# A change to a kernel

A Trainium2 kernel in raw Bass. Each change is traced through the code before it is run; then its result is given, and at the end why.

## The inputs

From the reference program:

~~~python
D_MODEL = 1024
BATCH = 1
SEQ = 512
DEPTH = 1
D_MIX = D_MODEL
GDN_HEADS = 4
GDN_DK = 128
GDN_DV = 128
GDN_CONV = 4
GDN_CHUNK = 64
NSA_HEADS = 8
NSA_KV = 2
NSA_DH = 64
CMP_BLOCK = 32
CMP_STRIDE = 16
CMP_HIDDEN = 128
SEL_BLOCK = 64
SEL_TOPK = 16
WINDOW = 512
SEL_QCHUNK = 32
WIN_QBLOCK = 128
ROPE_THETA = 500000.0
ROPE_DIM = NSA_DH // 4
D_FF = 2816
EPS = 1e-6
NEG = -1e30
BIG = 1e30
W_GDN_QKV = GDN_HEADS * (2 * GDN_DK + GDN_DV)
W_GDN_Z = GDN_HEADS * GDN_DV
W_GDN_A = GDN_HEADS
W_GDN_B = GDN_HEADS
W_NSA_Q = NSA_HEADS * NSA_DH
W_NSA_KV = 2 * NSA_KV * NSA_DH
W_NSA_GATE = 3 * NSA_HEADS
D_IN = W_GDN_QKV + W_GDN_Z + W_GDN_A + W_GDN_B + W_NSA_Q + 3 * W_NSA_KV + W_NSA_GATE
kernel_name = "hybrid_gdn_nsa_macaron_block"
_drawn_inputs = setup_inputs
def setup_inputs(seed: int = 0) -> dict:
    key = jax.random.key(seed)
    ks = jax.random.split(key, 24)
    f32 = jnp.float32
    def nrm(k, shape, scale):
        return jax.random.normal(k, shape, f32) * scale
    def gain(k, shape):
        return 1.0 + 0.02 * jax.random.normal(k, shape, f32)
    dt = jnp.exp(jax.random.uniform(ks[9], (DEPTH, GDN_HEADS), f32) * (jnp.log(0.1) - jnp.log(0.001)) + jnp.log(0.001))
    return {
        "x": jax.random.normal(ks[0], (BATCH, SEQ, D_MODEL), f32),
        "ffn1_norm": gain(ks[1], (DEPTH, D_MODEL)),
        "ffn1_w_gate": nrm(ks[2], (DEPTH, D_MODEL, D_FF), D_MODEL ** -0.5),
        "ffn1_w_up": nrm(ks[3], (DEPTH, D_MODEL, D_FF), D_MODEL ** -0.5),
        "ffn1_w_down": nrm(ks[4], (DEPTH, D_FF, D_MODEL), D_FF ** -0.5),
        "mix_norm": gain(ks[5], (DEPTH, D_MODEL)),
        "w_in": nrm(ks[6], (DEPTH, D_MODEL, D_IN), D_MODEL ** -0.5),
        "gdn_conv_w": nrm(ks[7], (DEPTH, GDN_CONV, W_GDN_QKV), GDN_CONV ** -0.5),
        "gdn_a_log": jnp.log(jax.random.uniform(ks[8], (DEPTH, GDN_HEADS), f32, 1.0, 16.0)),
        "gdn_dt_bias": dt + jnp.log(-jnp.expm1(-dt)),
        "gdn_out_norm": gain(ks[10], (DEPTH, GDN_DV)),
        "cmp_pe_k": nrm(ks[11], (DEPTH, CMP_BLOCK, NSA_DH), 0.1),
        "cmp_w1_k": nrm(ks[12], (DEPTH, CMP_BLOCK * NSA_DH, CMP_HIDDEN), (CMP_BLOCK * NSA_DH) ** -0.5),
        "cmp_w2_k": nrm(ks[13], (DEPTH, CMP_HIDDEN, NSA_DH), CMP_HIDDEN ** -0.5),
        "cmp_pe_v": nrm(ks[14], (DEPTH, CMP_BLOCK, NSA_DH), 0.1),
        "cmp_w1_v": nrm(ks[15], (DEPTH, CMP_BLOCK * NSA_DH, CMP_HIDDEN), (CMP_BLOCK * NSA_DH) ** -0.5),
        "cmp_w2_v": nrm(ks[16], (DEPTH, CMP_HIDDEN, NSA_DH), CMP_HIDDEN ** -0.5),
        "w_out": nrm(ks[17], (DEPTH, D_MIX, D_MODEL), D_MIX ** -0.5),
        "ffn2_norm": gain(ks[18], (DEPTH, D_MODEL)),
        "ffn2_w_gate": nrm(ks[19], (DEPTH, D_MODEL, D_FF), D_MODEL ** -0.5),
        "ffn2_w_up": nrm(ks[20], (DEPTH, D_MODEL, D_FF), D_MODEL ** -0.5),
        "ffn2_w_down": nrm(ks[21], (DEPTH, D_FF, D_MODEL), D_FF ** -0.5),
        "final_norm": gain(ks[22], (D_MODEL,)),
    }
def setup_inputs(seed=0):
    import zlib
    import numpy as np
    out = dict(_drawn_inputs(seed))
    spreads = {}
    factors = {'ffn1_norm': 5.504,
     'mix_norm': 3.997,
     'gdn_out_norm': 6.431,
     'cmp_pe_k': 8.0,
     'cmp_pe_v': 25.089,
     'ffn2_norm': 7.949,
     'final_norm': 7.972}
    for name, (base, spread) in spreads.items():
        noise = np.random.default_rng([zlib.crc32(name.encode()), seed]).standard_normal(out[name].shape)
        drawn = base * np.exp(spread * noise) if base else spread * noise
        out[name] = __import__('jax').numpy.asarray(drawn.astype(out[name].dtype))
    for name, factor in factors.items():
        out[name] = (out[name] * factor).astype(out[name].dtype)
    return out
~~~

## The kernel

This version passes the check below. Parts that the changes do not touch are left out, as marked.

~~~python
from collections import namedtuple
from contextlib import ExitStack
import concourse.bass as bass
from concourse import mybir
from concourse.alu_op_type import AluOpType as ALU
ACT = mybir.ActivationFunctionType
F32 = mybir.dt.float32
F32R = mybir.dt.float32r
BF16 = mybir.dt.bfloat16
AX_X = mybir.AxisListType.X
P = 128
SEQ = 512
D_MODEL = 1024
# ... lines 14 to 20 left out
GDN_HEADS, GDN_DK, CONV_TAPS, CHUNK = 4, 128, 4, 64
NSA_HEADS, NSA_KV, NSA_DH = 8, 2, 64
HPG = NSA_HEADS // NSA_KV
CMP_BLOCK, CMP_STRIDE, CMP_HIDDEN = 32, 16, 128
N_CMP = (SEQ - CMP_BLOCK) // CMP_STRIDE + 1
CMP_PAD = 32
# ... lines 27 to 35 left out
def columns(widths):
    at, out = 0, {}
# ... lines 38 to 47 left out
SLOT = 16 * P
HALF = 8 * P
PARTS = (8, 8, 6)
# ... lines 51 to 59 left out
CMP_STEPS = 4
# ... lines 61 to 73 left out
    for part, tiles in enumerate(PARTS):
# ... lines 75 to 83 left out
def down_pieces(part):
    out, at, half_at = [], sum(PARTS[:part]), 0
    for half, tiles in enumerate(HALVES):
# ... lines 87 to 117 left out
BACK = (["vn0"], ["s0"], ["vn1"], ["s1", "o"])
def gdn_rounds():
    out = []
    for p in range(PAIRS):
        t0, t1 = 2 * p, 2 * p + 1
        rounds = [[(p, "g_arg"), (p, "rb"), (p, "kk")], [], [(p, "c1")]]
        for l in range(1, 6):
            rounds += [[(p, "y%d" % l)], [(p, "t%d" % l), (p, "u%d" % l)] if l < 5 else [(p, "u5")]]
        rounds += [[(t0, "uu"), (t1, "uu")], [(p, "w0"), (p, "w1")]]
        if p == 0:
            rounds[1] += [(p, "kq"), (t0, "k_tok")]
            rounds.insert(2, [(t1, "k_tok"), (t0, "v_tok")])
            rounds[3] += [(t1, "v_tok")]
        else:
# ... lines 132 to 139 stand in the diff
                rounds[r] = rounds[r] + jobs
        out += rounds
    back = [[(TT - 2, n) for n in r] for r in BACK] + [[(TT - 1, n) for n in r] for r in BACK]
    return out + back
# ... lines 144 to 150 stand in the diff
NPAIR = TT * 2 * HPG
T_LAG, PV_LAG = 3, 4
NSLOT = NPAIR + PV_LAG + 1
# ... lines 154 to 159 left out
ZO_SLOT = {10 + h: h for h in range(GDN_HEADS)}
# ... lines 161 to 202 left out
def build(nc, dram, out):
    with ExitStack() as ctx:
        def sb(name, cols, dt=F32, side=None, stack=ctx):
            return stack.enter_context(nc.sbuf_tensor(name, [P, cols], dt, side=side) if side
                                       else nc.sbuf_tensor(name, [P, cols], dt))
        def sem(name):
            return ctx.enter_context(nc.semaphore(name))
# ... lines 210 to 214 left out
        ident_bf = sb("ident_bf", P, BF16)
        neg_causal_bf = sb("neg_causal_bf", P, BF16)
        zero_bf = sb("zero_bf", P, BF16)
# ... lines 218 to 246 left out
        B = {}
# ... lines 248 to 262 left out
        cv = right("cv", 2 * SEQ)[:, :].rearrange("p (b t) -> p b t", b=2)
        vnew = right("vnew", SEQ)[:, :].rearrange("p (h t) -> p h t", h=GDN_HEADS)
        for n in ("lt", "uinv", "tinv", "cm1"):
            B[n] = overlay(n)
        state = right("state", SEQ)[:, :].rearrange("p (h t) -> p h t", h=GDN_HEADS)
        state_dec = right("state_dec", SEQ)[:, :].rearrange("p (h t) -> p h t", h=GDN_HEADS)
# ... lines 269 to 274 left out
        kbg2 = pair_of("kbg2")
        vb2 = pair_of("vb2")
        for n, home in (("decay", h_raw[:, 0, :]), ("qk", h_raw[:, 1, :]), ("cm0", sq_sum[:, :])):
            B[n] = home.rearrange("p (h t) -> p h t", h=GDN_HEADS)
        kdec2 = sq
# ... lines 280 to 287 left out
        c_next = h_raw.rearrange("p b t -> p (b t)")
        kqv = sb("kqv", 12 * SEQ)[:, :].rearrange("p (t s) -> p t s", s=SEQ)
        nq_rot = sb("nq_rot", HPG * SEQ)[:, :].rearrange("p (t s) -> p t s", s=SEQ)
# ... lines 291 to 304 stand in the diff
        l2rms, l2r, gcl = sb("l2rms", 32), sb("l2r", 32), sb("gcl", 32)
        ea = sb("ea", 4)
        small_feat = z[:, 3, :]
# ... lines 308 to 310 left out
        sums = sb("sums", 2 * TT * NSA_HEADS)
        rsum = sb("rsum", 2 * NPAIR)
        fgate = sb("fgate", 2 * NPAIR)
        cmp_max, cmp_sum, cmp_f = sb("cmp_max", 32), sb("cmp_sum", 32), sb("cmp_f", 32)
# ... lines 315 to 324 stand in the diff
            a, b = KEPT_AT[name]
            return consts[:, a:b]
        def param(name):
            a, b = PARAM_AT[name]
            return params[:, a:b]
        ident, tri, ones = const("ident"), const("tri"), const("ones")[:, 0:1]
        norm_w = param("norms").rearrange("p (m k) -> p m k", k=KT)
        conv_w = param("conv_w").rearrange("p (t j) -> p t j", j=CONV_TAPS)
        def other_half(c):
            return slice((1 - c) * CHUNK, (2 - c) * CHUNK)
        def over(col, n):
            return col.unsqueeze(2).to_broadcast([P, col.shape[1], n])
        def per_head(m, heads=GDN_HEADS):
            return m.unsqueeze(1).to_broadcast([P, heads, m.shape[1]])
        def h4(bank):
            return banks[bank][:, :].rearrange("p (h t) -> p h t", h=4)
# ... lines 341 to 353 left out
        consts_bf = sem("consts_bf")
# ... lines 355 to 419 left out
        half_lo = sem("half_lo")
        half_done = sem("half_done")
# ... lines 422 to 428 stand in the diff
        kcvc_mm = sem("kcvc_mm")
        kc_ready = sem("kc_ready")
# ... lines 431 to 433 left out
        cum_mm = sem("cum_mm")
# ... lines 435 to 455 left out
        job_done = sem("job_done")
        neg_g_ready = sem("neg_g_ready")
# ... lines 458 to 470 stand in the diff
        y_copied = sem("y_copied")
        usb_ready = sem("usb_ready")
        wsb_ready = sem("wsb_ready")
        vnew_ready = sem("vnew_ready")
        sdec_ready = sem("sdec_ready")
        state_ready = sem("state_ready")
        o_ready = sem("o_ready")
        o_sq = sem("o_sq")
# ... lines 479 to 497 left out
        def act_square(act, m, k):
# ... lines 499 to 501 left out
            act.activation(sq[:, k % 2, :], x[:, k, :], ACT.Square).then_inc(sq_ready, 1)
        def act_head_square(act, c):
            act.wait_ge(x_landed[c], 16)
            act.activation(SQ_HEAD[c], x[:, 2 * c:2 * c + 2, :], ACT.Square).then_inc(head_sq, 1)
        def dve_head_sum(dve, c):
# ... lines 507 to 509 left out
            dve.tensor_tensor(sq, sq, SQ_HEAD[c], ALU.add).then_inc(head_sum, 1)
        def dve_head_fold(dve):
            dve.wait_ge(head_sum, 3)
            dve.tensor_tensor(sq_sum[:, :], sq[:, 0, :], sq[:, 1, :], ALU.add).then_inc(head_sum, 1)
# ... lines 514 to 555 left out
        def act_r(act, m):
            act.wait_ge(bc_ready, m + 1)
            act.activation(r_sb, banks[7][:, :], ACT.Copy).then_inc(r_ready, 1)
# ... lines 559 to 569 left out
        def act_hb(act, f, b):
# ... lines 571 to 573 left out
            act.activation(hb_hi[:, b], HB_RAW[b], ACT.Copy).then_inc(hb_hi_ready, 1)
# ... lines 575 to 725 left out
        def pe_down(pe, st):
# ... lines 727 to 729 left out
            if st.at < 2:
                pe.wait_ge(post_done, 5 * (st.n - 1 + st.at))
# ... lines 732 to 788 left out
        def dve_last(dve):
            st = FFN[1][-1]
            def add(half, ab):
# ... lines 792 to 818 left out
        def act_last(act):
            st = FFN[1][-1]
            act.activation(root_first, eps_col, ACT.Sqrt)
            def square(half, ab):
# ... lines 823 to 825 left out
                act.activation(sq[:, ab, t], x[:, 2 * st.at + ab, t], ACT.Square).then_inc(last_sq, 1)
            def root(half):
                act.wait_ge(last_ss, half + 1)
                act.activation(rms[:, 2 * half:2 * half + 2], spare_bank(half)[:, 0:2], ACT.Sqrt,
                               scale=1.0 / D_MODEL, bias=eps_col).then_inc(last_rms, 1)
# ... lines 831 to 1043 left out
        def pool_sums(pool, m):
            pool_clear(pool, m)
            for k in range(KT - 2 if m == 3 else KT - 1):
# ... lines 1047 to 1049 left out
                pool.tensor_tensor(sq_sum[:, :], sq_sum[:, :], sq[:, k % 2, :], ALU.add).then_inc(sq_summed, 1)
        def sp_consts(sp):
# ... lines 1052 to 1056 left out
            for c in range(2):
                ch = slice(c * CHUNK, (c + 1) * CHUNK)
                neg, lev = [dram["consts"][ch, CONST_AT[n][0]:CONST_AT[n][1]] for n in COMPACT]
                sp.dma_start(neg_c[ch], neg[:, ch]).then_inc(compact_landed, 16)
# ... lines 1061 to 1074 left out
        def sp_ffn(sp, f):
            steps = FFN[f]
            for i, st in enumerate(steps):
# ... lines 1078 to 1092 left out
                else:
                    here = raw[:, par, 0:2 * st.tiles * P].rearrange("p (o n) -> p o n", o=2)
# ... lines 1095 to 1113 left out
        def sp_cmp(sp, piece):
            cols = half_cols(piece)
            sp.dma_start(raw[:, 0, cols], dram["w1"][piece // 2, :, cols]).then_inc(w1_landed_after(piece)[0], 16)
        def sp_mixer(sp):
# ... lines 1118 to 1140 left out
            for o in range(OUT_STEPS):
# ... lines 1142 to 1145 left out
                here = raw[:, o % 2, :].rearrange("p (b k n) -> p b k n", b=2, k=KT)
                rows = dram["w_out"][o, :, :].rearrange("p (b k n) -> p b k n", b=2, k=KT)
                sp.dma_start(here[:, :, 0:4, :], rows[:, :, 0:4, :]).then_inc(raw_landed[o % 2], 16)
# ... lines 1149 to 1154 left out
        def act_split(act, step, cols=SLOT):
# ... lines 1156 to 1160 left out
            act.activation(w_hi[:, par, 0:cols], raw[:, par, 0:cols], ACT.Copy).then_inc(hi_ready, 1)
# ... lines 1162 to 1168 left out
        def act_half_split(act, n):
# ... lines 1170 to 1176 left out
            act.activation(w_hi[:, 1, c], raw[:, par, c], ACT.Copy).then_inc(half_hi, 1)
# ... lines 1178 to 1183 left out
        def pe_projection(pe):
# ... lines 1185 to 1195 left out
            for m in range(1, FULL_STEPS):
# ... lines 1197 to 1212 left out
                if 1 <= m - 1 <= 4:
                    for ab in range(2):
                        t = 2 * (m - 2) + ab
                        pe.wait_ge(kqv_sq, t + 1)
                        for tt in range(TT):
# ... lines 1218 to 1222 left out
                            for c in range(2):
                                tok = slice(tt * P + c * CHUNK, tt * P + (c + 1) * CHUNK)
# ... lines 1225 to 1227 left out
        def pe_half(pe, n, g):
# ... lines 1229 to 1241 left out
            if n < 2:
                for t, k in V_ORDER[2 * a:2 * b]:
                    if n == 0 and (t, k) == (0, 0):
                        pe.wait_ge(proj_evac, CONV_EVACS)
                    tok, w = slice(t * P, (t + 1) * P), slice((4 * n + k) * 2 * P, (4 * n + k + 1) * 2 * P)
# ... lines 1247 to 1269 left out
        def dve_half_end(dve, n):
# ... lines 1271 to 1273 left out
            if kind == "cmp":
# ... lines 1275 to 1278 left out
                for r in (1, 0):
# ... lines 1280 to 1282 left out
                    dve.tensor_tensor(cmp_in[ab][:, r, :].rearrange("p (n i) -> p n i", i=CMP_STRIDE),
                                      cmp_in[ab][:, 0, :].rearrange("p (n i) -> p n i", i=CMP_STRIDE),
                                      pos[:, i].unsqueeze(1).to_broadcast([P, SEQ // CMP_STRIDE, CMP_STRIDE]),
                                      ALU.add).then_inc(cmp_in_ready, 1)
# ... lines 1287 to 1302 left out
        def dve_rope(dve, r):
            src, dst = rope_source(r)
            dve.wait_ge(proj_evac, CONV_EVACS + r + 1)
            dve.tensor_tensor(dst, src, const("cos"), ALU.mult).then_inc(rope_a, 1)
# ... lines 1307 to 1309 left out
            dve.tensor_tensor(z[:, 2 + r % 2, :], rope_bank(r)[:, :], const("sin"), ALU.mult).then_inc(rope_b, 1)
            dve.wait_ge(rope_a, r + 1)
            dve.wait_ge(rope_b, r + 1)
            dve.tensor_tensor(dst, dst, z[:, 2 + r % 2, :], ALU.add).then_inc(rope_ready, 1)
        def act_projection(act):
            for m in range(FULL_STEPS):
                if m == 2:
                    act.wait_ge(small_t, 1)
                    act.activation(small, banks[5][:, 0:P].rearrange("p (t n) -> p t n", t=TT),
                                   ACT.Copy).then_inc(small_evac, 1)
# ... lines 1320 to 1324 left out
                if FULL_KIND[m] == "conv":
                    for ab in range(2):
                        t = 2 * conv_pair(m) + ab
                        act.wait_ge(conv_step, CONV_TAPS * (t + 1))
                        act.activation(kqv[:, t, :], cv[:, ab, :], ACT.Silu).then_inc(kqv_ready, 1)
                        if t < 2 * GDN_HEADS:
# ... lines 1331 to 1333 left out
                            act.activation(sq[:, ab, :], kqv[:, t, :], ACT.Square).then_inc(kqv_sq, 1)
                if m == 5:
                    act_scalars(act)
        def dve_projection(dve):
            for m in range(FULL_STEPS):
# ... lines 1339 to 1357 left out
                if FULL_KIND[m] == "small":
# ... lines 1359 to 1362 left out
                    for c in range(2):
                        ch = slice(c * CHUNK, (c + 1) * CHUNK)
                        dve.tensor_copy(ident_c[ch], ident[ch, ch]).then_inc(compact_ready, 1)
                        dve.tensor_copy(ident_turned[:, ch], ident[:, other_half(c)]).then_inc(turned_ready, 1)
# ... lines 1367 to 1369 left out
                if m == 2:
                    dve.wait_ge(small_evac, 1)
                    dve.tensor_tensor(tiny["apd"][:, :].rearrange("p (t h) -> p t h", t=TT), small[:, :, 0:4],
                                      per_head(param("dt_bias"), TT), ALU.add).then_inc(tiny_dve, 1)
                if FULL_KIND[m] == "conv":
                    for ab in range(2):
# ... lines 1376 to 1381 left out
                        for j in range(CONV_TAPS):
# ... lines 1383 to 1386 left out
                            else:
                                dve.wait_ge(conv_step, CONV_TAPS * t + j)
                                c = dve.scalar_tensor_tensor(cv[:, ab, :], tap, w, cv[:, ab, :],
                                                             ALU.mult, ALU.add)
# ... lines 1391 to 1393 left out
        def act_scalars(act):
# ... lines 1395 to 1398 left out
            act.activation(tiny["a_abs"][:, :], tiny["apd"][:, :], ACT.Abs).then_inc(tiny_act, 1)
            act.wait_ge(tiny_act, 2)
            act.activation(tiny["a_exp"][:, :], tiny["a_abs"][:, :], ACT.Exp, scale=-1.0).then_inc(tiny_act, 1)
            act.wait_ge(tiny_act, 3)
            act.activation(tiny["a_ln"][:, :], tiny["a_exp"][:, :], ACT.Ln, bias=ones).then_inc(tiny_act, 1)
            act.activation(ea[:, :], param("a_log"), ACT.Exp).then_inc(tiny_act, 1)
            act.activation(sg_exp, small[:, :, 4:32], ACT.Exp, scale=-1.0).then_inc(tiny_act, 1)
        def act_scalars_end(act):
            act.wait_ge(gcl_ready, 1)
# ... lines 1408 to 1413 stand in the diff
            dve.tensor_scalar(tiny["a_max"][:, :], tiny["apd"][:, :], 0.0, None, ALU.max).then_inc(tiny_dve, 1)
            dve.wait_ge(tiny_dve, 3)
            dve.wait_ge(tiny_act, 4)
            dve.tensor_tensor(tiny["a_max"][:, :], tiny["a_max"][:, :], tiny["a_ln"][:, :], ALU.add)\
# ... lines 1418 to 1420 left out
            dve.scalar_tensor_tensor(tt4(tiny["g"][:, :]), tt4(tiny["a_max"][:, :]), -1.0, per_head(ea[:, :], TT),
                                     ALU.mult, ALU.mult).then_inc(tiny_dve, 1)
            dve.wait_ge(tiny_act, 6)
            dve.tensor_scalar(sg_exp, sg_exp, 1.0, None, ALU.add).then_inc(tiny_dve, 1)
            dve.wait_ge(tiny_dve, 6)
            dve.reciprocal(sg, sg_exp).then_inc(tiny_dve, 1)
        def dve_chunk_sums(dve):
            dve.wait_ge(cum_mm, 1)
# ... lines 1429 to 1433 left out
            dve.tensor_tensor(tt4(tiny["rb"][:, :]), tt4(l2r[:, 0:16]), sg[:, :, 0:4], ALU.mult)\
               .then_inc(tiny_dve, 1)
        def dve_scalars_end(dve):
            dve.wait_ge(tiny_dve, 9)
            dve.wait_ge(tiny_act, 7)
            dve.tensor_tensor(tiny["s_kbg"][:, :], tiny["rb"][:, :], tiny["eg"][:, :], ALU.mult)\
               .then_inc(tiny_dve, 1)
            dve.wait_ge(tiny_act, 8)
            dve.tensor_tensor(tiny["s_kd"][:, :], l2r[:, 0:16], tiny["ekd"][:, :], ALU.mult)\
               .then_inc(tiny_dve, 1)
            dve.tensor_scalar(tiny["rqs"][:, :], l2r[:, 16:32], GDN_DK ** -0.5, None, ALU.mult)\
               .then_inc(tiny_dve, 1)
            dve.wait_ge(tiny_dve, 12)
            dve.tensor_tensor(tiny["rq2"][:, :], tiny["rqs"][:, :], tiny["rqs"][:, :], ALU.mult)\
               .then_inc(tiny_dve, 1)
        def pe_scalars(pe):
            pe.wait_ge(tiny_dve, 5)
# ... lines 1451 to 1456 stand in the diff
            pe.wait_ge(*w1_landed_after(piece))
            if piece == 0:
                pe.wait_ge(cmp_in_ready, 4)
                pe.wait_ge(v_evac, TT)
                pe.wait_ge(consts_bf, 3)
                for g in range(2):
                    pe.matmul(banks[2 + g][0:FOLDS * CMP_PAD, 0:2 * P], zero_bf[:, 0:FOLDS * CMP_PAD],
                              ident_bf[:, :].unsqueeze(1).to_broadcast([P, 2, P]), start=True, stop=False)
# ... lines 1465 to 1472 left out
        def act_hid_parts(act):
            act.wait_ge(cmp_done, 2 * CMP_STEPS)
            for g in range(2):
                act.activation(hid_parts[0:FOLDS * CMP_PAD, g, :], banks[2 + g][0:FOLDS * CMP_PAD, 0:2 * P], ACT.Copy).then_inc(hid_parts_ready, 1)
        def pe_hid(pe):
            pe.wait_ge(hid_parts_ready, 2)
            pe.wait_ge(fold_ready, FOLDS)
            for kv in range(2):
                for g in range(2):
                    at = CMP_PAD * (2 * kv + g)
# ... lines 1483 to 1510 left out
        def act_cmp_pt(act, b):
            act.wait_ge(cmp_pt, b + 1)
            act.activation(p_cmp_t[:, 4 * b:4 * b + 4, :], h4(2 + b), ACT.Copy).then_inc(cmp_pt_evac, 1)
        def pe_scalars(pe):
            pe.wait_ge(tiny_dve, 5)
# ... lines 1516 to 1521 stand in the diff
            for g in range(2):
                act.activation(hid_k[:, g * CMP_PAD:g * CMP_PAD + N_CMP],
                               banks[3][:, 2 * P + CMP_PAD * g:2 * P + CMP_PAD * g + N_CMP], ACT.Silu)\
                   .then_inc(hid_ready, 1)
            for g in range(2):
                at = 2 * P + CMP_PAD * (2 + g)
                act.activation(hid_v[:, g, :].rearrange("p (h n) -> p h n", h=HPG)[:, :, 0:N_CMP],
                               per_head(banks[3][:, at:at + N_CMP], HPG), ACT.Silu).then_inc(hid_ready, 1)
# ... lines 1530 to 1540 left out
        def dve_scores(dve):
# ... lines 1542 to 1544 left out
            for g in range(2):
                bank = banks[2 + g][:, :].rearrange("p (t h n) -> p t h n", t=TT, h=HPG)
                dve.tensor_tensor(s_cmp[:, g], bank, neg, ALU.add).then_inc(cmp_dve, 1)
        def act_cmp_exp(act):
            act.wait_ge(cmp_dve, 4)
            act.activation(s_cmp, s_cmp, ACT.Exp).then_inc(cmp_exp, 1)
        def dve_cmp_softmax(dve, i):
# ... lines 1552 to 1561 left out
            elif i == 3:
# ... lines 1563 to 1566 left out
                dve.tensor_reduce(cmp_sum[:, :], flat, AX_X, ALU.add).then_inc(cmp_dve, 1)
# ... lines 1568 to 1590 left out
        def pe_attention(pe, i):
            if i == 0:
                pe.wait_ge(rope_ready, 6)
                pe.wait_ge(consts_bf, 3)
                pe.wait_ge(proj_evac, CONV_EVACS + 10)
            if i == 1:
                pe.wait_ge(state_ready, 2 * TT + 1)
                pe.wait_ge(o_ready, TT)
# ... lines 1599 to 1644 left out
            if i in FAC_SLOT:
                pe.wait_ge(turned_ready, 2)
                for h in FAC_SLOT[i]:
                    pe.wait_ge(on_ready, h + 1)
                    pe.wait_ge(exp_done, 2 * NPAIR - 3 + h)
                    for tt in range(TT):
                        here = slice(tt * P, (tt + 1) * P)
# ... lines 1652 to 1660 left out
        def act_out_piece(act, piece):
# ... lines 1662 to 1667 left out
            act.activation(w_hi[:, par, c], raw[:, par, c], ACT.Copy).then_inc(hi_ready if piece == 3 else piece_hi, 1)
# ... lines 1669 to 1673 left out
        def act_attention(act, i):
            if T_LAG <= i < NPAIR + T_LAG:
# ... lines 1676 to 1680 left out
                act.activation(p_att_t[u % 4][:, 0:n], t_bank(u)[:, 0:n], ACT.Copy).then_inc(pt_evac_a, 1)
# ... lines 1682 to 1693 left out
            if i - PV_LAG in TILE_ENDS:
                t = TILE_ENDS[i - PV_LAG]
                act.wait_ge(pv_done, i - PV_LAG + 1)
                act.activation(h_hi[:, 4:8, t * P:(t + 1) * P],
                               o_bank(t)[:, :].rearrange("p (h t) -> p h t", h=4), ACT.Copy).then_inc(ocat_hi, 1)
            if i in FAC_SLOT:
                for h in FAC_SLOT[i]:
                    act.wait_ge(og_ready, h + 1)
                    act.activation(h_hi[:, h, :], z[:, h, :], ACT.Copy).then_inc(og_hi, 1)
        def dve_attention(dve, i):
# ... lines 1704 to 1729 left out
            if i in ZO_SLOT:
# ... lines 1731 to 1733 left out
                dve.tensor_tensor(o_h, o_h, over(tiny["fac"][:, h:16:4], P), ALU.mult).then_inc(on_ready, 1)
# ... lines 1735 to 1747 left out
            if i - PV_LAG in TILE_ENDS:
                t = TILE_ENDS[i - PV_LAG]
                here = slice(t * P, (t + 1) * P)
                dve.wait_ge(ocat_hi, TILE_AT[t] + 1)
                dve.tensor_tensor(h_lo[:, 4:8, here], o_bank(t)[:, :].rearrange("p (h t) -> p h t", h=4),
                                  h_hi[:, 4:8, here].bitcast(F32), ALU.subtract).then_inc(ocat_lo, 1)
        def pool_scale(pool, i):
            if i < NPAIR:
                n = (ATT_PAIRS[i][0] + 1) * P
                pool.wait_ge(f_ready, 2 * i + 2)
                for g in range(2):
                    u = 2 * i + g
# ... lines 1760 to 1766 stand in the diff
            q = RING_AT[(n, name)] - 3
            if q < 0:
# ... lines 1769 to 1775 stand in the diff
                       "vn0": [(vnew_ready, 2 * t + 1)], "vn1": [(vnew_ready, 2 * t + 2)],
                       "s0": [(state_ready, 2 * t + 2)],
                       "s1": [(state_ready, 2 * t + 3)]}
            for l in range(1, 6):
                emptied["y%d" % l] = [(y_copied, 5 * t + l)]
                emptied["t%d" % l] = [(t_ready, 5 * t + 1 + l)]
                emptied["u%d" % l] = [(u_ready, 6 * t + 1 + l)]
            for which, count in emptied[job]:
                pe.wait_ge(which, count)
        def level_of(name):
            return int(name[1]) if name[0] in "ytu" and name[1:].isdigit() else 0
        def pe_gdn(pe, n, name):
            if name in ("g_arg", "rb", "kk", "kq", "c1") or level_of(name):
                pe_gdn_pair(pe, n, name)
            elif name == "w0":
                pe_gdn_w(pe, n)
            elif name != "w1":
                pe_gdn_tile(pe, n, name)
        def pe_gdn_pair(pe, p, name):
# ... lines 1795 to 1806 left out
            elif name == "c1":
                pe.wait_ge(c_ready, 6 * p + 1)
            elif name[0] == "y":
                pe.wait_ge(c_ready, 6 * p + l + 1)
# ... lines 1811 to 1814 left out
            for q in range(2 * GDN_HEADS):
                tt, h = 2 * p + q // GDN_HEADS, q % GDN_HEADS
                for c in range(2):
                    ch = slice(c * CHUNK, (c + 1) * CHUNK)
                    tok = slice(tt * P + c * CHUNK, tt * P + (c + 1) * CHUNK)
# ... lines 1820 to 1836 left out
                    mm = pe.matmul(o[ch, q, :], a, b, start=True, stop=True)
            mm.then_inc(job_done, 1)
        def pe_gdn_w(pe, p):
            gdn_bank_free(pe, p, "w0")
            gdn_bank_free(pe, p, "w1")
            pe.wait_ge(k_tok_ready, 4 * p + 4)
            pe.wait_ge(u_ready, 6 * p + 6)
            for q in range(2 * GDN_HEADS):
                for c in range(2):
                    ch = slice(c * CHUNK, (c + 1) * CHUNK)
                    mm = pe.matmul(h8(gbank(p, "w%d" % c))[:, q, :], T4["kbg"][q // GDN_HEADS][ch, q % GDN_HEADS, :],
                                   C["uinv"][ch, q, :], start=True, stop=True)
            mm.then_inc(job_done, 1)
        def pe_gdn_tile(pe, tt, name):
            here = slice(tt * P, (tt + 1) * P)
            p, s = tt // 2, tt % 2
            c = int(name[-1]) if name[-1].isdigit() else 0
# ... lines 1854 to 1868 stand in the diff
                     "o": [(qk_ready, p + 1), (vnew_ready, 2 * tt + 2)]}
            for which, count in waits.get(name, []):
                pe.wait_ge(which, count)
            for h in range(GDN_HEADS):
                q = GDN_HEADS * s + h
                scalar = slice(4 * tt + h, 4 * tt + h + 1)
                if name == "v_tok" and tt == 0 and h == 0:
                    pe.wait_ge(kqv_ready, 12)
                if name == "k_tok":
# ... lines 1878 to 1901 stand in the diff
            if name == "g_arg":
                act.wait_ge(darg_ready, n + 1)
                act.activation(C["decay"], C["decay"], ACT.Exp).then_inc(decay_ready, 1)
# ... lines 1905 to 1914 stand in the diff
            elif name in ("w0", "w1"):
                if name == "w0":
# ... lines 1917 to 1931 stand in the diff
                dve_gdn_pair(dve, n, name)
            else:
                dve_gdn_tile(dve, n, name)
        def dve_gdn_pair(dve, p, name):
            b = h8(gbank(p, name))
            l = level_of(name)
            if name == "g_arg":
                dve.wait_ge(neg_g_ready, p + 1)
# ... lines 1940 to 1947 stand in the diff
                dve.tensor_tensor(C["lt"], b, C["lt"], ALU.mult).then_inc(lt_ready, 1)
            elif name == "kq":
                dve.tensor_tensor(C["qk"], b, C["decay"], ALU.mult).then_inc(qk_ready, 1)
            elif name == "c1":
                dve.wait_ge(compact_ready, 2)
                dve.tensor_tensor(C["tinv"], per_q(ident_c), b, ALU.subtract).then_inc(t_ready, 1)
            elif name[0] == "t":
                dve.wait_ge(t_ready, 5 * p + l)
                dve.tensor_tensor(C["tinv"], C["tinv"], b, ALU.subtract).then_inc(t_ready, 1)
            else:
                dve.wait_ge(u_ready, 6 * p + l)
                dve.tensor_tensor(C["uinv"], C["uinv"], b, ALU.subtract).then_inc(u_ready, 1)
        def dve_gdn_tile(dve, tt, name):
            b = h4(gbank(tt, name))
            s = tt % 2
            if name == "k_tok":
                dve.wait_ge(tiny_dve, 11)
                dve.tensor_tensor(T4["kbg"][s], b, over(tcol("s_kbg", tt), P), ALU.mult).then_inc(k_tok_ready, 1)
                dve.tensor_tensor(T4["kdec"][s], b, over(tcol("s_kd", tt), P), ALU.mult).then_inc(k_tok_ready, 1)
            elif name == "v_tok":
                dve.tensor_tensor(T4["vb"][s], b, over(sg[:, tt, 0:4], P), ALU.mult).then_inc(v_tok_ready, 1)
            elif name[:2] == "vn":
# ... lines 1970 to 1975 stand in the diff
        def pool_gdn(pool, n, name):
            here = slice(n * P, (n + 1) * P)
            def below(l):
                if l == 0:
                    pool.wait_ge(lt_ready, n + 1)
                if l >= 2:
                    done(pool, n, "c1" if l == 2 else "y%d" % (l - 2))
                if l == 2:
                    pool.wait_ge(u_ready, 6 * n + 1)
                pool.tensor_tensor(C["cm%d" % (l % 2)], C["lt"], per_q(level_c[:, l, :]), ALU.mult)\
                    .then_inc(c_ready, 1)
            def negated(p):
# ... lines 1988 to 1993 left out
                pool.tensor_tensor(C["decay"], per_q(neg_c), over(pcol(gcl, p), CHUNK), ALU.subtract)\
                    .then_inc(neg_g_ready, 1)
            if name == "g_arg":
                if n == 0:
                    negated(0)
# ... lines 1999 to 2013 stand in the diff
                pool.tensor_tensor(C["uinv"], per_q(ident_c), C["cm0"], ALU.subtract).then_inc(u_ready, 1)
                below(1)
# ... lines 2016 to 2019 left out
            elif name == "u5" and n + 1 < PAIRS:
                negated(n + 1)
# ... lines 2022 to 2029 stand in the diff
            dve.tensor_tensor(tiny["vv"][:, :], tiny["ssq"][:, :], tiny["rq2"][:, :], ALU.mult)\
               .then_inc(fin_dve, 1)
        def dve_gdn_fin(dve):
            dve.wait_ge(fin_act, 1)
            dve.reciprocal(tiny["o_rstd"][:, :], tiny["o_rms"][:, :]).then_inc(fin_dve, 1)
            dve.wait_ge(fin_dve, 2)
            dve.tensor_tensor(tiny["fac"][:, :], tiny["o_rstd"][:, :], tiny["rqs"][:, :], ALU.mult)\
               .then_inc(fin_dve, 1)
        def act_gdn_rms(act):
            act.wait_ge(fin_dve, 1)
            act.activation(tiny["o_rms"][:, :], tiny["vv"][:, :], ACT.Sqrt, scale=1.0 / GDN_DK, bias=eps_col)\
# ... lines 2041 to 2113 left out
        def act_mixer(act):
# ... lines 2115 to 2121 left out
            act.activation(ident_bf[:, :], ident, ACT.Copy).then_inc(consts_bf, 1)
            act.activation(neg_causal_bf[:, :], const("neg_causal"), ACT.Copy).then_inc(consts_bf, 1)
            act.activation(zero_bf[:, :], ident, ACT.Copy, scale=0.0).then_inc(consts_bf, 1)
# ... lines 2125 to 2172 left out
        def pool_mixer(pool):
# ... lines 2174 to 2178 left out
            pool.memset(state, 0.0).then_inc(state_ready, 1)
# ... lines 2180 to 2264 left out
    same = (i // CHUNK) == (j // CHUNK)
# ... lines 2266 to 2272 left out
    half = ROPE_DIM // 2
# ... lines 2274 to 2291 left out
def lay_out(inp, np):
# ... lines 2293 to 2308 left out
        row = 0
        for half, tiles in enumerate(HALVES):
# ... lines 2311 to 2314 left out
    tiles = w_in[:, TILE_COLS].reshape(KT, P, 12, 2, P)
# ... lines 2316 to 2321 left out
    w1 = np.stack([a["cmp_w1_k"][0], a["cmp_w1_v"][0]]).reshape(2, 2, 16, NSA_DH, CMP_HIDDEN)
    w1 = w1.transpose(0, 1, 3, 2, 4).reshape(CMP_STEPS, NSA_DH, SLOT)
# ... lines 2324 to 2359 left out
~~~

## The check

Each version is built for the chip and then run in the instruction-level simulator with its race detector on. The run must end, and the outputs must be finite and agree with the reference within bounds. A version can fail by a data race, a semaphore race, a deadlock, NaN or inf, wrong values, a read of memory that it has not written, or a refusal by the build. The simulator fills memory that was never written with NaN and refuses most reads of bytes that still belong to an earlier tile.

## Change 1, to the kernel above

~~~diff
--- before.py
+++ after.py
@@ -132,8 +132,6 @@
             rounds[8] += [(p, "kq")]
             rounds[9] += [(t0, "k_tok"), (t1, "k_tok")]
             rounds[10] += [(t0, "v_tok"), (t1, "v_tok")]
-        rounds[-4] += [(t0, "g_bc")]
-        rounds[-3] += [(t1, "g_bc")]
         if p:
             back = [[(t0 - 2, n) for n in r] for r in BACK] + [[(t0 - 1, n) for n in r] for r in BACK]
             for r, jobs in enumerate(back):
@@ -144,7 +142,7 @@
 ROUNDS = gdn_rounds()
 JOBS = [j for r in ROUNDS for j in r if j[1] != "w0"]
 JOB_AT = {j: i for i, j in enumerate(JOBS)}
-RING_JOBS = [j for r in ROUNDS for j in r if j[1] != "o"]
+RING_JOBS = [j for r in ROUNDS for j in r]
 RING_AT = {j: i for i, j in enumerate(RING_JOBS)}
 NJ = len(JOBS)
 FOLDS = 3
@@ -291,14 +289,14 @@
         pre = pre_flat.rearrange("p (b t) -> p b t", b=2)
         hid_parts = pre_flat[:, 0:4 * P].rearrange("p (g n) -> p g n", g=2)
         p_cmp_t = pre_flat[:, 0:8 * P].rearrange("p (n t) -> p n t", t=P)
-        qe2 = cv
+        oq2 = cv
         ident_c = sb("ident_c", CHUNK)[:, :]
         ident_turned = sb("ident_turned", P)[:, :]
         fold = sb("fold", CMP_PAD)[:, :]
         small = sb("small", TT * 32)[:, :].rearrange("p (t n) -> p t n", t=TT)
         kc = sb("kc", CMP_PAD)
         hid_k = sb("hid_k", 2 * CMP_PAD)
-        g_last = sb("g_last", 2 * 2 * GDN_HEADS)[:, :].rearrange("p (b h c) -> p b h c", b=2, c=2)
+        e_sums = sb("e_sums", 3 * 16)
         tiny_names = ["apd", "a_abs", "a_exp", "a_ln", "a_max", "g", "eg", "ekd", "rb", "s_kbg", "s_kd", "s_b",
                       "dgl", "ssq", "rqs", "rq2", "vv", "o_rms", "o_rstd", "fac"]
         tiny = {n: sb("t_" + n, 16) for n in tiny_names}
@@ -315,10 +313,9 @@
         B["ysb"] = ysb
         C = {n: eight(ap.rearrange("p h t -> p (h t)")) for n, ap in B.items()}
         T4 = {}
-        for n, ap in (("kbg", kbg2), ("vb", vb2), ("kdec", kdec2), ("qe", qe2)):
+        for n, ap in (("kbg", kbg2), ("vb", vb2), ("kdec", kdec2), ("oq", oq2)):
             T4[n] = [ap[:, i, :].rearrange("p (h t) -> p h t", h=GDN_HEADS) for i in range(2)]
         wt = [eight(kbg2[:, i, :]) for i in range(2)]
-        egbc = [B["lt"], B["cm0"]]
         cmp_in = [pre[:, :, 0:SEQ], s_cmp.rearrange("p g t h n -> p g (t h n)")]
         banks = [ctx.enter_context(nc.psum_tensor(f"bank{i}", [P, SEQ], F32)) for i in range(8)]
         def const(name):
@@ -422,7 +419,7 @@
         cmp_in_ready = sem("cmp_in_ready")
         cmp_scaled = sem("cmp_scaled")
         cmp_done = sem("cmp_done")
-        g_last_ready = sem("g_last_ready")
+        e_ready = sem("e_ready")
         hid_ready = sem("hid_ready")
         small_t = sem("small_t")
         small_f = sem("small_f")
@@ -458,13 +455,12 @@
         k_tok_ready = sem("k_tok_ready")
         v_tok_ready = sem("v_tok_ready")
         darg_ready = sem("darg_ready")
-        egbc_ready = sem("egbc_ready")
         decay_ready = sem("decay_ready")
         decay_k_ready = sem("decay_k_ready")
         decay_b_ready = sem("decay_b_ready")
         lt_ready = sem("lt_ready")
         qk_ready = sem("qk_ready")
-        qe_ready = sem("qe_ready")
+        oq_ready = sem("oq_ready")
         c_ready = sem("c_ready")
         t_ready = sem("t_ready")
         u_ready = sem("u_ready")
@@ -1408,6 +1404,8 @@
             act.activation(tiny["eg"][:, :], gcl[:, 0:16], ACT.Exp).then_inc(tiny_act, 1)
             act.wait_ge(tiny_dve, 8)
             act.activation(tiny["ekd"][:, :], tiny["dgl"][:, :], ACT.Exp).then_inc(tiny_act, 1)
+            act.wait_ge(cum_mm, 2)
+            act.activation(e_sums[:, :], banks[7][:, 0:48], ACT.Exp).then_inc(e_ready, 1)
         def dve_scalars(dve):
             dve.wait_ge(tiny_act, 1)
             dve.reciprocal(l2r[:, :], l2rms[:, :]).then_inc(tiny_dve, 1)
@@ -1451,6 +1449,14 @@
             pe.matmul(banks[6][:, 288:304], tri, tiny["g"][:, :], start=True, stop=True)
             pe.matmul(banks[6][:, 304:320], const("chunk_ones"), tiny["g"][:, :], start=True, stop=True)\
               .then_inc(cum_mm, 1)
+            for c in range(2):
+                ch = slice(c * CHUNK, (c + 1) * CHUNK)
+                pe.matmul(banks[7][:, 16 * c:16 * (c + 1)], ones[ch].to_broadcast([CHUNK, P]), tiny["g"][ch, :],
+                          start=True, stop=True)
+            for c in range(2):
+                ch = slice(c * CHUNK, (c + 1) * CHUNK)
+                mm = pe.matmul(banks[7][other_half(c), 32:48], tri[:, ch], tiny["g"][:, :], start=True, stop=True)
+            mm.then_inc(cum_mm, 1)
         def pe_cmp(pe, piece):
             c, part = piece // 2, piece % 2
             kv, par = c // 2, c % 2
@@ -1516,6 +1522,14 @@
             pe.matmul(banks[6][:, 288:304], tri, tiny["g"][:, :], start=True, stop=True)
             pe.matmul(banks[6][:, 304:320], const("chunk_ones"), tiny["g"][:, :], start=True, stop=True)\
               .then_inc(cum_mm, 1)
+            for c in range(2):
+                ch = slice(c * CHUNK, (c + 1) * CHUNK)
+                pe.matmul(banks[7][:, 16 * c:16 * (c + 1)], ones[ch].to_broadcast([CHUNK, P]), tiny["g"][ch, :],
+                          start=True, stop=True)
+            for c in range(2):
+                ch = slice(c * CHUNK, (c + 1) * CHUNK)
+                mm = pe.matmul(banks[7][other_half(c), 32:48], tri[:, ch], tiny["g"][:, :], start=True, stop=True)
+            mm.then_inc(cum_mm, 1)
         def act_hid(act):
             act.wait_ge(hid_mm, 1)
             act.wait_ge(pads_set, 4)
@@ -1760,7 +1774,7 @@
                     pool.tensor_scalar(p_att[u % 6][:, 0:n], p_att[u % 6][:, 0:n], fgate[:, u:u + 1], None,
                                        ALU.mult).then_inc(scaled, 1)
         def gbank(tt, name):
-            return 4 + RING_AT[(tt, name)] % 3 if name != "o" else 7
+            return 4 + RING_AT[(tt, name)] % 3
         def done(eng, tt, name):
             eng.wait_ge(job_done, JOB_AT[(tt, name)] + 1)
         def gdn_bank_free(pe, n, name):
@@ -1769,7 +1783,7 @@
                 return
             t, job = RING_JOBS[q]
             emptied = {"k_tok": [(k_tok_ready, 2 * t + 2)], "v_tok": [(v_tok_ready, t + 1)],
-                       "g_arg": [(darg_ready, t + 1)], "g_bc": [(egbc_ready, t + 1)],
+                       "g_arg": [(darg_ready, t + 1)], "o": [(o_ready, t + 1)],
                        "rb": [(decay_b_ready, t + 1)], "kk": [(lt_ready, t + 1)],
                        "kq": [(qk_ready, t + 1)], "c1": [(t_ready, 5 * t + 1)],
                        "uu": [(usb_ready, t + 1)], "w0": [(wsb_ready, 2 * t + 1)], "w1": [(wsb_ready, 2 * t + 2)],
@@ -1854,15 +1868,11 @@
             ch = slice(c * CHUNK, (c + 1) * CHUNK)
             o = h4(gbank(tt, name))
             o_acc = h4(7)
-            if name != "o":
-                gdn_bank_free(pe, tt, name)
-            if name == "vn0":
-                pe.wait_ge(consts_bf, 3)
-                if tt:
-                    pe.wait_ge(o_ready, tt)
-                pe.matmul(o_acc, zero_bf[:, :], per_head(ident_bf[:, :]), start=True, stop=False)
+            gdn_bank_free(pe, tt, name)
+            if name == "vn0" and tt:
+                pe.wait_ge(oq_ready, GDN_HEADS * tt)
             waits = {"uu": [(u_ready, 6 * p + 6), (v_tok_ready, tt + 1)],
-                     "vn0": [(wsb_ready, 2 * p + 2), (state_ready, 2 * tt + 1), (qe_ready, tt + 1)],
+                     "vn0": [(wsb_ready, 2 * p + 2), (state_ready, 2 * tt + 1), (e_ready, 1)],
                      "vn1": [(state_ready, 2 * tt + 2)],
                      "s0": [(vnew_ready, 2 * tt + 1)],
                      "s1": [(vnew_ready, 2 * tt + 2)],
@@ -1878,24 +1888,22 @@
                     mm = pe.transpose(o[:, h, :], kqv[:, h, here], ident)
                 elif name == "v_tok":
                     mm = pe.transpose(o[:, h, :], kqv[:, 8 + h, here], ident)
-                elif name == "g_bc":
-                    mm = pe.matmul(o[:, h, :], tiny["g"][:, scalar].to_broadcast([P, P]), tri,
-                                   start=True, stop=True)
                 elif name == "uu":
                     for i in range(2):
                         half = slice(i * CHUNK, (i + 1) * CHUNK)
                         mm = pe.matmul(o[half, h, :], C["uinv"][half, q, :], T4["vb"][s][half, h, :],
                                        start=True, stop=True)
                 elif name[:2] == "vn":
-                    pe.matmul(o_acc[other_half(c), h, :], T4["qe"][s][:, h, ch], state[:, h, :], start=False, stop=False)
+                    tok = slice(tt * P + c * CHUNK, tt * P + (c + 1) * CHUNK)
+                    pe.matmul(o_acc[other_half(c), h, :], kqv[:, 4 + h, tok], state[:, h, :], start=True, stop=True)
                     mm = pe.matmul(o[ch, h, :], wt[c][:, q, :], state[:, h, :], start=True, stop=True)
                 elif name in ("s0", "s1"):
                     mm = pe.matmul(o[:, h, :], T4["kdec"][s][ch, h, :], vnew[ch, h, :], start=True, stop=True)
                 else:
                     for i in range(2):
                         half = slice(i * CHUNK, (i + 1) * CHUNK)
-                        mm = pe.matmul(o_acc[other_half(i), h, :], C["qk"][half, q, :], vnew[half, h, :],
-                                       start=False, stop=h == GDN_HEADS - 1)
+                        mm = pe.matmul(o[other_half(i), h, :], C["qk"][half, q, :], vnew[half, h, :],
+                                       start=True, stop=True)
             mm.then_inc(job_done, 1)
         def act_gdn(act, n, name):
             here = slice(n * P, (n + 1) * P)
@@ -1905,10 +1913,15 @@
             elif name[0] == "y":
                 done(act, n, name)
                 act.activation(C["ysb"], h8(gbank(n, name)), ACT.Copy).then_inc(y_copied, 1)
-            elif name == "g_bc":
+            elif name == "vn1":
                 done(act, n, name)
-                act.wait_ge(c_ready, 6 * (n // 2) + 6)
-                act.activation(egbc[n % 2], h4(gbank(n, name)), ACT.Exp).then_inc(egbc_ready, 1)
+                if n >= 2:
+                    act.wait_ge(o_ready, n - 1)
+                    act.wait_ge(o_sq, GDN_HEADS * (n - 1))
+                for h in range(GDN_HEADS):
+                    c = 32 + 4 * n + h
+                    act.activation(T4["oq"][n % 2][:, h, :], h4(7)[:, h, :], ACT.Copy, scale=e_sums[:, c:c + 1])\
+                       .then_inc(oq_ready, 1)
             elif name == "uu":
                 done(act, n, name)
                 act.activation(T4["vb"][n % 2], h4(gbank(n, name)), ACT.Copy).then_inc(usb_ready, 1)
@@ -1917,15 +1930,13 @@
                     done(act, n, "w1")
                 act.activation(wt[int(name[1])], h8(gbank(n, name)), ACT.Copy).then_inc(wsb_ready, 1)
             elif name == "o":
-                done(act, n, name)
-                act.activation(kqv[:, 8:12, here], h4(7), ACT.Copy).then_inc(o_ready, 1)
                 act.wait_ge(o_ready, n + 1)
                 for h in range(GDN_HEADS):
                     c = 4 * n + h
-                    act.activation(T4["qe"][n % 2][:, h, :], kqv[:, 8 + h, here], ACT.Square,
+                    act.activation(T4["oq"][n % 2][:, h, :], kqv[:, 8 + h, here], ACT.Square,
                                    accum_out=tiny["ssq"][:, c:c + 1]).then_inc(o_sq, 1)
         def dve_gdn(dve, n, name):
-            if name[0] == "y" or name in ("uu", "w0", "w1", "o", "g_bc"):
+            if name[0] == "y" or name in ("uu", "w0", "w1"):
                 return
             done(dve, n, name)
             if name in ("g_arg", "rb", "kk", "kq", "c1") or level_of(name):
@@ -1940,8 +1951,6 @@
                 dve.tensor_tensor(C["decay"], b, C["decay"], ALU.add).then_inc(darg_ready, 1)
             elif name == "rb":
                 dve.wait_ge(decay_k_ready, p + 1)
-                if p:
-                    dve.wait_ge(qe_ready, 2 * p)
                 dve.tensor_tensor(C["lt"], b, C["decay"], ALU.mult).then_inc(decay_b_ready, 1)
             elif name == "kk":
                 dve.wait_ge(decay_b_ready, p + 1)
@@ -1970,6 +1979,10 @@
                 ch = slice(int(name[2]) * CHUNK, (int(name[2]) + 1) * CHUNK)
                 dve.wait_ge(usb_ready, tt + 1)
                 dve.tensor_tensor(vnew[ch], T4["vb"][s][ch], b[ch], ALU.subtract).then_inc(vnew_ready, 1)
+            elif name == "o":
+                dve.wait_ge(oq_ready, GDN_HEADS * (tt + 1))
+                here = slice(tt * P, (tt + 1) * P)
+                dve.tensor_tensor(kqv[:, 8:12, here], T4["oq"][s], b, ALU.add).then_inc(o_ready, 1)
             else:
                 dve.wait_ge(sdec_ready, 2 * tt + int(name[1]) + 1)
                 dve.tensor_tensor(state, state_dec, b, ALU.add).then_inc(state_ready, 1)
@@ -1999,15 +2012,6 @@
                 pool.wait_ge(decay_ready, n + 1)
                 pool.tensor_tensor(C["decay"], C["decay"], over(pcol(l2r, n), CHUNK), ALU.mult)\
                     .then_inc(decay_k_ready, 1)
-            elif name == "g_bc":
-                pool.wait_ge(egbc_ready, n + 1)
-                if n >= 2:
-                    pool.wait_ge(sdec_ready, 2 * n - 2)
-                pool.tensor_copy(g_last[:, n % 2], egbc[n % 2].rearrange("p h (c t) -> p h c t", c=2)
-                                 [:, :, :, CHUNK - 1]).then_inc(g_last_ready, 1)
-                if n >= 2:
-                    pool.wait_ge(o_sq, 4 * (n - 1))
-                pool.tensor_tensor(T4["qe"][n % 2], kqv[:, 4:8, here], egbc[n % 2], ALU.mult).then_inc(qe_ready, 1)
             elif name == "kk":
                 below(0)
                 pool.wait_ge(c_ready, 6 * n + 1)
@@ -2022,8 +2026,9 @@
             elif name in ("vn0", "vn1"):
                 c = int(name[2])
                 pool.wait_ge(state_ready, 2 * n + c + 1)
-                pool.wait_ge(g_last_ready, n + 1)
-                pool.tensor_tensor(state_dec, state, g_last[:, n % 2, :, c:c + 1].to_broadcast(
+                pool.wait_ge(e_ready, 1)
+                at = 16 * c + 4 * n
+                pool.tensor_tensor(state_dec, state, e_sums[:, at:at + 4].unsqueeze(2).to_broadcast(
                     [P, GDN_HEADS, GDN_DK]), ALU.mult).then_inc(sdec_ready, 1)
         def dve_gdn_rms(dve):
             dve.wait_ge(o_sq, 4 * TT)
~~~

### Trace

1. Hunks in order.
- Rounds: the `g_bc` jobs go. `RING_JOBS` now takes `o`.
- Buffers: `qe2` becomes `oq2`, still `cv`. `g_last` (16 columns) becomes `e_sums` (48). The `egbc` aliases of `lt` and `cm0` go.
- Semaphores: `g_last_ready`, `egbc_ready` and `qe_ready` go; `e_ready` and `oq_ready` come.
- `act_scalars_end`: an Exp of `banks[7][:, 0:48]` into `e_sums`.
- `pe_scalars` (defined twice, same edit): four matmuls into bank 7, and a second `cum_mm`.
- `gbank`/`emptied`: `o` uses banks 4 to 6, freed by `o_ready`.
- `pe_gdn_tile`: `vn` writes q·state to bank 7 with start=True; `o` writes its ring bank.
- ACT: `vn1` scales bank 7 into `oq`; `o` keeps only the squares.
- DVE: `o` adds `oq` and the ring bank into `kqv`; `rb` loses a wait.
- Pool: the `g_bc` block goes; `vn` scales by `e_sums`.

2. Is all of `e_sums` defined? Columns 0:16 and 16:32 are written on 128 partitions with `ones[ch].to_broadcast([CHUNK, P])`. Columns 32:48 get partitions 64-127 for c=0 and 0-63 for c=1. The Exp reads exactly those 48 columns after `act.wait_ge(cum_mm, 2)`. No byte is left unwritten. `e_sums` grows SBUF by 128 bytes per partition net.

3. Do the indices agree? `g` has column 4*tt+h. Pool's `at = 16 * c + 4 * n` takes the chunk-c sums of tile n, the exponent that `g_last` took from position `CHUNK - 1`. ACT's `c = 32 + 4 * n + h` takes the running sum; n=3, h=3 gives column 47. Rows are turned: chunk 0's tokens sit in partitions 64-127, both in `banks[7][other_half(c), 32:48]` and in `o_acc[other_half(c), h, :]`. The `o` product also goes to `other_half(i)`. Scaling a row after the product equals scaling q's columns before it, so the values match the removed `qe` path, provided `tri` is a per-chunk triangle, as its use for `gcl` beside `chunk_ones` suggests.

4. Accumulation flags: formerly bank 7 gathered with start=False over a zeroed bank. Now every product is start=True, stop=True at its own columns and partitions, and the addition moves to DVE. The Trainium skill states that `first_mm` clears written-bits, not data, over the bank and the quadrants written. Nothing later adds there, so no partial sum is lost.

5. Bank 7 over time. ACT's Exp reads it; the first later GDN write is `vn0` of tile 0, which has `(e_ready, 1)` in its waits before the loop. For tt=1, `pe.wait_ge(oq_ready, GDN_HEADS * tt)` waits for 4, the four ACT reads of tile 0; for tt=3 it waits for 12. ACT reads after `done(act, n, "vn1")`, and PE completes matmuls in issue order, so the `vn0` products have landed too. Attention's `pe.wait_ge(o_ready, TT)` implies all 16 `oq_ready`, through DVE's wait. These accesses are ordered.

6. What used bank 7 just before `pe_scalars`? `act_r` reads it for the norm broadcast. The definition of `rope_bank` and much of the projection are left out, so whether another reader holds bank 7 then is not decidable here.

7. The two chunk-sum matmuls: c=0 has operand partitions 0-63, c=1 has 64-127. They are different row tiles, and both write bank 7 on all four quadrants, at columns 0:16 and 16:32. The Trainium skill's PSUM page warns that two TensorE writes from different row tiles of one tiling mode into one bank and quadrant collide, with an error at four or more columns. No wait separates them. The `w0`/`w1` matmuls use different banks for their row halves, and `uu` and `o` use different quadrants. This is a real hardware hazard; whether the race detector follows row tiles within one engine's queue is not shown. It remains the open risk.

8. `oq` buffers. The first write, at `vn1` of tile 0, lands in `cv` after the last Silu read it: `v_tok` made PE wait for `kqv_ready` 12 before any `vn1` job. Tile 2 reuses slot 0: `o_ready` n-1 = 1 means DVE has read tile 0's, and `o_sq` 4 means the squares have written. DVE reads after `oq_ready` 4*(tt+1). The squares overwrite only after `o_ready` n+1. Every reuse has its wait.

9. `e_sums` readers: Pool waits `e_ready`. ACT's `vn1` has no direct wait on it, but `job_done` for `vn1` follows PE's wait on `e_ready`, which orders the write.

10. Removed waits. DVE `rb` of pair 1 overwrites `lt`; Pool's last read of pair 0's `lt` raises `c_ready` to 6. The old chain to that went through ACT's `c_ready` wait. Now `y5` makes PE wait for `c_ready` 6p+l+1 = 6, and DVE's `done` for `rb` of pair 1 follows `y5` in `JOBS`; the ordering stands. For `cm0`, Pool rewrites it in pair 1 after `lt_ready` 2, which follows PE's pair-0 reads. `state_dec` still waits `state_ready` 2n+c+1. The dropped `consts_bf` wait covered `zero_bf`, no longer used in `vn0`; the other printed users have their own.

11. New `vn` operand `kqv[:, 4 + h, tok]`: `kqv_ready` 12 was waited on PE at the first `v_tok`, covering all twelve tiles. The DVE `o` write to `kqv[:, 8:12, here]` comes after that tile's `v_tok` transpose, since `uu` and `vn` depend on `v_tok_ready`.

12. Could `o` in the ring deadlock? The job three places after `o` waits `o_ready` t+1. DVE's `o` needs `job_done` for `o` and ACT's `vn1`, both earlier in `JOBS`. ACT `vn1` of tile 2 needs `o_ready` 1 and `o_sq` 4, from tile 0. ACT `o` waits on DVE's `o` of the same tile, and DVE's steps before that (`s1`) use only Pool and earlier jobs. Every printed wait points backwards. `cum_mm` reaching 2 leaves `dve_chunk_sums`'s wait for 1 valid, since bank 6's matmuls complete first.

13. Operand legality: ACT reads PSUM with a [P, 1] scale; DVE `o` has one PSUM input and one SBUF input; Pool touches only SBUF. All are allowed.

14. Weighing: values, ring and buffer reuse close. The riskiest new access is the write and read of bank 7, closed towards GDN by `(e_ready, 1)` and `oq_ready`. What stays open is step 7's row-tile overlap and step 6's unseen users, either of which would show as a data race. A pass is the more likely forecast.

Verdict before the run: it passes the check (chance of passing: 66 in 100).

### Result

The version failed with a data race.

~~~text
PsumBankConflict: PSUM bank conflict (core 0): PE WRITE(bank7) and the earlier PE WRITE(bank7) both use PSUM bank 7, partitions 0-31, and nothing orders them: the earlier instruction is PE instruction #2703 and engine PE is only synchronized with PE instructions through #2652. PSUM collision: two Tensor Engine matmuls from different row tiles (stationary operands at SBUF partitions 0 and 64, tiling mode 64x128) write the same PSUM bank quadrant (partitions 0-127 and 0-127) without ordering. The PE array runs different row tiles of one tiling mode concurrently; on trn2 this is NRT error 1004 (PSUM_COLLISION) at 4 or more fp32 columns per matmul and silently wrong sums at 1-2 columns.
Prior Instruction I-6669 :  PE Matmult out=[dt.float32@bank7_set:[[512, 128], [1, 16]]] in=[dt.float32@t_g_set:[[16, 64], [1, 16]], dt.float32@consts_set+128:[[1922, 64], [0, 128]]] start_tensor_calc=True stop_tensor_calc=True tile_size=(64, 128) tile_position=(0, 0) 
Current Instruction I-6670 :  PE Matmult out=[dt.float32@bank7_set+16:[[512, 128], [1, 16]]] in=[dt.float32@t_g_set+1024:[[16, 64], [1, 16]], dt.float32@consts_set+123136:[[1922, 64], [0, 128]]] start_tensor_calc=True stop_tensor_calc=True tile_size=(64, 128) tile_position=(64, 0) 
~~~

## Trying a fix

Step 7 found it: I-6669 and I-6670 are its two `ones[ch]` matmuls, columns 0:16 and 16:32 of bank 7, row tiles 0 and 64. The repair needs one row tile; column `c * CHUNK` of `chunk_ones` selects chunk c over 128 rows. Both definitions are mended.

~~~diff
--- before.py
+++ after.py
@@ -1451,6 +1451,6 @@
               .then_inc(cum_mm, 1)
             for c in range(2):
-                ch = slice(c * CHUNK, (c + 1) * CHUNK)
-                pe.matmul(banks[7][:, 16 * c:16 * (c + 1)], ones[ch].to_broadcast([CHUNK, P]), tiny["g"][ch, :],
+                pick = const("chunk_ones")[:, c * CHUNK:c * CHUNK + 1]
+                pe.matmul(banks[7][:, 16 * c:16 * (c + 1)], pick.to_broadcast([P, P]), tiny["g"][:, :],
                           start=True, stop=True)
             for c in range(2):
@@ -1524,6 +1524,6 @@
               .then_inc(cum_mm, 1)
             for c in range(2):
-                ch = slice(c * CHUNK, (c + 1) * CHUNK)
-                pe.matmul(banks[7][:, 16 * c:16 * (c + 1)], ones[ch].to_broadcast([CHUNK, P]), tiny["g"][ch, :],
+                pick = const("chunk_ones")[:, c * CHUNK:c * CHUNK + 1]
+                pe.matmul(banks[7][:, 16 * c:16 * (c + 1)], pick.to_broadcast([P, P]), tiny["g"][:, :],
                           start=True, stop=True)
             for c in range(2):
~~~

Both matmuls now contract all 128 partitions, so they share one row tile and queue order suffices. The other chunk's terms are multiplied by zero, which keeps the sums if `chunk_ones` is the block mask its use beside `tri` suggests. No semaphore count or buffer changes. The remaining risk is a second fault the first one hid, likely another left-out user of bank 7 near the Exp; a pass is the more likely result. Chance of passing: 77 in 100.

The patched version passed the check.

The pass confirms that with both operands on 128 partitions the conflict is gone and the values agree. The definition of `chunk_ones` is among the left-out lines, so that its column `c * CHUNK` is the chunk's mask is inferred from that agreement. The patched version was not run on a chip. The patch cures the fault and gives up no part of the change. One row tile was not the only possible repair: a separate bank for one of the two matmuls, or a wait for the first to complete before the second, would also end the conflict. The later `pe_scalars` definition replaces the earlier one, so the run does not test the earlier edit.

## Why change 1 failed

The deciding rule is on the Trainium skill's PSUM page: two TensorE writes from different row tiles of one tiling mode into one bank and quadrant collide unless ordered, and disjoint columns do not help. At 16 fp32 columns per matmul the pair would end in error 1004 on the chip. Before the change the running sums came from `g_bc` matmuls, whose operands spanned all 128 partitions, so no second row tile arose.

The trace in hindsight. Step 7 found the right pair, rule and columns, and called it "a real hardware hazard", then left it because "whether the race detector follows row tiles within one engine's queue is not shown". Step 14 turned that doubt into a pass. The check counts the PSUM bank conflict as a data race, and the code already showed that no `wait_ge` stands between the two trips.

Step 7's remark on `w0`/`w1` holds: in `pe_gdn_w` each c has its own job, `"w%d" % c`, and so its own ring bank; that keeps those row halves apart. For `uu` and `o` the two halves write different partition halves, so different quadrants, as step 7 said.

Step 6 named no fault, only unseen bank 7 users; the patched version keeps the same bank 7 writes, and its pass in the simulator shows no conflict there.

To carry over. When a change splits a contraction over groups of partitions, compare the row tiles of matmuls that no wait separates and the bank and quadrants they write: different row tiles of one tiling mode that write one bank and quadrant can collide, even at disjoint columns, and the order of one engine's queue does not prevent it.
